# A change to a kernel

A Trainium2 kernel in raw Bass. Each change is traced through the code before it is run; then its result is given, and at the end why.

## The inputs

From the reference program:

~~~python
D_MODEL = 1024
BATCH = 1
SEQ = 256
DEPTH = 2
N_HEADS = 16
HEAD_DIM = D_MODEL // N_HEADS
Q_BLOCK = 128
POOL_WINDOWS = (2, 4, 8, 16)
N_POOL_GROUPS = len(POOL_WINDOWS)
POOL_CH = D_MODEL // N_POOL_GROUPS
N_EXPERTS = 32
N_EXPERT_GROUPS = 4
EXPERTS_PER_GROUP = N_EXPERTS // N_EXPERT_GROUPS
TOPK_GROUPS = 1
TOP_K = 2
D_FF_EXPERT = D_MODEL // 2
EXPERT_BLOCK = 256
N_MIXERS = 2
N_ATTN = (DEPTH + 1) // 2
N_POOL = DEPTH // 2
RMS_EPS = 1e-6
N_EVEN = (DEPTH + 1) // 2
N_ODD = DEPTH // 2
M_WIDTH = D_MODEL // 2
M_HEADS = 4
M_HEAD_DIM = M_WIDTH // M_HEADS
M_CONV = 4
QKV_BLOCK = 4
M_CHUNK = 64
S_WIDTH = D_MODEL // 2
S_GROUP = 16
S_GROUPS = S_WIDTH // S_GROUP
S_STATE = 64
DT_MIN = 1e-3
DT_MAX = 1e-1
IN_EVEN = 2 * M_WIDTH + S_WIDTH
MIX_EVEN = M_WIDTH + S_WIDTH
H_EXPAND = 128
H_HEADS = D_MODEL // H_EXPAND
H_WIDTH = H_HEADS * H_EXPAND
H_CHUNK = 64
IN_ODD = 4 * H_WIDTH
D_FF = -(-8 * D_MODEL // (3 * 256)) * 256
EPS = 1e-6
_drawn_inputs = setup_inputs
def setup_inputs(seed=0):
    out = dict(first_inputs(seed))
    for name, value in second_inputs(seed + 1).items():
        if name != "x":
            out[name + "_2"] = value
    return out
def setup_inputs(seed=0):
    import zlib
    import numpy as np
    out = dict(_drawn_inputs(seed))
    spreads = {}
    factors = {'ab_conv_b_2': 4.808,
     'ab_a_re_2': 200.0,
     'ab_b_glu_2': 27.221,
     'c_lb_raw_2': 7.749,
     'ab_a_im_2': 31.6,
     'ab_log_dt_2': 34.472,
     'ab_b_re_2': 43.696,
     'ab_b_im_2': 43.944,
     'ab_c_re_2': 43.12,
     'ab_c_im_2': 44.504}
    for name, (base, spread) in spreads.items():
        noise = np.random.default_rng([zlib.crc32(name.encode()), seed]).standard_normal(out[name].shape)
        drawn = base * np.exp(spread * noise) if base else spread * noise
        out[name] = __import__('jax').numpy.asarray(drawn.astype(out[name].dtype))
    for name, factor in factors.items():
        out[name] = (out[name] * factor).astype(out[name].dtype)
    return out
~~~

## The kernel

This version passes the check below. Parts that the changes do not touch are left out, as marked.

~~~python
from contextlib import ExitStack
import numpy as np
import concourse.bass as bass
from concourse import mybir
ALU = mybir.AluOpType
ACT = mybir.ActivationFunctionType
F32 = mybir.dt.float32
I32 = mybir.dt.int32
U32 = mybir.dt.uint32
AX = mybir.AxisListType
P = 128
D = 1024
S = 256
TT = S // P
KD = D // P
N_HEADS, HEAD_DIM = 16, 64
WINDOWS = (2, 4, 8, 16)
N_EXPERTS, N_GROUPS, D_FF = 32, 4, 512
GROUP = N_EXPERTS // N_GROUPS
SLOTS = 32
QUAD = P // SLOTS
FIRST_QUADS = N_EXPERTS // QUAD
MORE = 2 * S // SLOTS
QUADS = FIRST_QUADS + MORE // QUAD
M_WIDTH, M_HEADS, M_CONV = 512, 4, 4
M_DIM = M_WIDTH // M_HEADS
S_WIDTH, S_GROUPS, S_STATE, S_GROUP = 512, 32, 64, 16
S_PAIRS = S_GROUPS // 2
# ... lines 29 to 34 stand in the diff
def shape_constants():
    p = np.arange(P)[:, None]
    c = np.arange(P)[None, :]
# ... lines 38 to 43 stand in the diff
        "mask_ts": np.where(c > p, NEG, 0.0),
        "mask_st": np.where(p > c, NEG, 0.0),
        "iota": np.broadcast_to(c, (P, P)),
        "inverse_count": np.broadcast_to(
            np.stack([1.0 / np.minimum(t + 1, w) for w in WINDOWS]).reshape(1, -1), (P, 4 * S)),
# ... lines 49 to 56 stand in the diff
    at, where = 0, {}
    for name, a in parts.items():
        where[name] = (at, a.shape[1])
        at += a.shape[1]
    return np.concatenate([np.asarray(a, np.float32) for a in parts.values()], 1), where
CONSTANTS, CONSTANT_AT = shape_constants()
# ... lines 63 to 69 stand in the diff
        self.eng, self.sem, self.n = eng, sem, 0
    def __call__(self, ins):
        self.n += 1
        ins.then_inc(self.sem, 1)
        self.eng.wait_ge(self.sem, self.n)
        return ins
class WeightRing:
    def __init__(self, buffer, landed, used):
        self.buffer, self.landed, self.used = buffer, landed, used
        self.units = []
        self.landed_at = []
        self.total = [0] * RING
        self.next = 0
    def add(self, key, source, k, n, loads=1):
        slot = len(self.units) % RING
        self.total[slot] += 16 * loads
        self.units.append((key, source, k, n))
        self.landed_at.append(self.total[slot])
    def view(self, n, k, m):
        return self.buffer[:, n % RING, 0:k * m].rearrange("p (k m) -> p k m", k=k)
    def take(self, pe, key):
        n = self.next
        self.next += 1
        want, _, k, m = self.units[n]
        assert want == key, (want, key)
        pe.wait_ge(self.landed[n % RING], self.landed_at[n])
# ... lines 96 to 102 stand in the diff
        def sem(name):
            return ctx.enter_context(nc.semaphore(name))
        consts = sb("consts", [P, CONSTANTS.shape[1]])
        ring_buffer = sb("ring_buffer", [P, RING, UNIT])
        x = sb("x", [P, TT, D])
# ... lines 108 to 116 stand in the diff
        def const(name, rows=P):
            at, n = CONSTANT_AT[name]
            return consts[0:rows, at:at + n]
# ... lines 120 to 127 stand in the diff
            return cols[:, col_at[name] + i:col_at[name] + i + n]
        def carve():
            at = [0]
            def take(*shape, dt=F32):
                n = int(np.prod(shape))
                v = arena[:, at[0]:at[0] + n]
                at[0] += n
                assert at[0] <= 17 * 1024, at
                if dt is not F32:
                    v = v.bitcast(dt)
                names = "abcd"[:len(shape)]
                return v.rearrange(f"p ({' '.join(names)}) -> p {' '.join(names)}",
                                   **dict(zip(names, shape))) if len(shape) > 1 else v
            return take
        weights_landed = [sem(f"weights_landed{i}") for i in range(RING)]
        weights_used = sem("weights_used")
        stage_done = sem("stage_done")
        dve_step = sem("dve_step")
        ring = WeightRing(ring_buffer, weights_landed, weights_used)
        chain = {}
        uses = {"norm": 0, "turned norm": 0, "normed residual": 0}
# ... lines 149 to 154 stand in the diff
            for n, f in enumerate(programs[name]):
                if n:
                    eng.wait_ge(stage_done, 4 * n)
                if f is not None:
                    f(eng)
                eng.drain().then_inc(stage_done, 1)
        def release(pe):
            pe.drain().then_inc(weights_used, 1)
        def stream_units(first, last):
            def f(sp):
                for n in range(first, last):
                    _, source, k, m = ring.units[n]
                    if n >= RING:
                        sp.wait_ge(weights_used, n - RING + 1)
                    sp.dma_start(ring.view(n, k, m), source).then_inc(weights_landed[n % RING], 16)
            return f
        loaded = sem("loaded")
# ... lines 172 to 264 stand in the diff
            uses["turned norm"] += turn
            ssq, ms, rt, rstd = small[:, 0:2], small[:, 2:4], small[:, 4:6], small[:, 6:8]
            def act_(act):
                for t in range(TT):
# ... lines 269 to 274 stand in the diff
                        o, i = hT[:, k, :], ps[:, k // 2, (k % 2) * S:(k % 2 + 1) * S]
                        act.activation(o, i, ACT.Identity, scale=scale_cols[:, k:k + 1],
                                       bias=shift_cols[:, k:k + 1] if shift_cols is not None else 0.0)
            def dve_(dve):
                v = chain["dve"]
                dve.wait_ge(summed, TT * (u + 1))
                dve.tensor_scalar(ms, ssq, 1.0 / D, EPS, ALU.mult, ALU.add).then_inc(meaned, 1)
                dve.wait_ge(rooted, u + 1)
# ... lines 283 to 288 stand in the diff
                        o, i = hT[:, k, :], ps[:, k // 2, (k % 2) * S:(k % 2 + 1) * S]
                        if shift_cols is not None:
                            dve.tensor_scalar(o, i, scale_cols[:, k:k + 1], shift_cols[:, k:k + 1], ALU.mult, ALU.add)
# ... lines 292 to 297 stand in the diff
                for k in range(KD):
                    for t in range(TT):
                        ins = pe.transpose(ps[:, k // 2, (k % 2) * S + t * P:(k % 2) * S + (t + 1) * P],
                                           xn[:, t, k * P:(k + 1) * P], ident)
                    if k % 2:
                        ins.then_inc(turned, 1)
            stage(pe_, act_, dve_)
        def attention():
            w_in, w_o = A["attn_w_in"][0], A["attn_w_o"][0]
            n0 = len(ring.units)
# ... lines 308 to 317 stand in the diff
            probs = take(2, 2, S)
            probsT = take(2, 512)
# ... lines 320 to 326 left out
            bias_loaded = sem("attn_bias_loaded")
# ... lines 328 to 357 left out
            def take_projection(eng, n, copy):
                eng.wait_ge(p_ready, n + 1)
                if n < 16:
                    copy(qkT[:, n, :], ps[:, n % 8, 0:S]).then_inc(p_taken, 1)
                else:
                    c, t = divmod(n - 16, 2)
                    copy(v_tok[:, t, c * 512:(c + 1) * 512], ps[:, n % 8, :]).then_inc(p_taken, 1)
            def proj_dve(dve):
# ... lines 366 to 369 left out
                dve.wait_ge(bias_loaded, 16)
# ... lines 371 to 374 left out
            def proj_act(act):
                act.dma_start(fbias, A["attn_f_bias"].partition_broadcast(P).rearrange("p a h -> p (a h)")).then_inc(bias_loaded, 16)
# ... lines 377 to 393 left out
            def gate_pe(pe):
# ... lines 395 to 397 left out
                pe.matmul(ps[:, 0, 16:32], const("upto"), lf[:, 1, :], start=False, stop=True).then_inc(d, 1)
# ... lines 399 to 404 left out
            turned, copied, mixed, stored = sem("attn_turned"), sem("attn_copied"), sem("attn_mixed"), sem("attn_stored")
            N = 16
            def scores(pe, i):
                qt, pair = divmod(i, 8)
# ... lines 409 to 411 left out
                for j in range(2):
                    rows = slice(64 * j, 64 * j + 64)
                    bank = ps[:, 2 * (i % 2) + j, :]
# ... lines 415 to 420 left out
            def weigh(pe, i):
                qt, pair = divmod(i, 8)
# ... lines 423 to 425 left out
                for j in range(2):
                    for kt in range(qt + 1):
                        m = j * (qt + 1) + kt
                        ins = pe.transpose(ps[:, 4 + i % 2, m * P:(m + 1) * P], probs[:, i % 2, j, kt * P:(kt + 1) * P], ident)
                ins.then_inc(turned, 1)
# ... lines 431 to 443 stand in the diff
                for i in range(N + 2):
                    if i < N:
                        scores(pe, i)
                    if 1 <= i <= N:
# ... lines 448 to 453 stand in the diff
                    keys = (qt + 1) * P
                    act.wait_ge(biased, i + 1)
                    if i >= 2:
                        act.wait_ge(turned, i - 1)
                    for j in range(2):
                        act.activation(probs[:, i % 2, j, 0:keys], ps[:, 2 * (i % 2) + j, 0:keys], ACT.Exp,
# ... lines 460 to 465 stand in the diff
                        keys = (qt + 1) * P
                        dve.wait_ge(scored, i + 1)
# ... lines 468 to 486 left out
                        dve.tensor_copy(probsT[:, m % 2, 0:n], ps[:, 4 + m % 2, 0:n]).then_inc(copied, 1)
                    if 2 <= i:
# ... lines 489 to 495 stand in the diff
            ready = sem(f"{tag}_ready")
            scratch = xn
            def pe_(pe):
# ... lines 499 to 506 left out
            def dve_(dve):
                v = chain["dve"]
                for c in range(2):
                    for t in range(TT):
                        half = slice(512 * c, 512 * c + 512)
# ... lines 512 to 517 left out
        quad_signals = [sem("quad_" + n) for n in (
            "picked", "weighted", "w_turned", "w_copied", "g_ready", "u_ready", "silu_done", "prod_done", "xa_ready",
# ... lines 520 to 527 stand in the diff
            scores = take(TT, N_EXPERTS)
            sel = take(TT, N_EXPERTS)
# ... lines 530 to 533 left out
            group_f = take(TT)
            group_mask, penalty = take(TT, N_GROUPS), take(TT, N_GROUPS)
# ... lines 536 to 547 left out
            ended = take(MORE, N_EXPERTS)
# ... lines 549 to 559 left out
            def route_act(act):
                act.dma_start(router, A["router_w"].rearrange("(k p) e -> p k e", p=P)).then_inc(small_loaded, 16)
                act.dma_start(rbias, A["router_bias"].partition_broadcast(P)).then_inc(small_loaded, 16)
# ... lines 563 to 565 left out
            def route_pe(pe):
# ... lines 567 to 577 left out
                pe.matmul(ps[:, 1, 64:96], ones, member[:, 1, :], start=False, stop=True).then_inc(ranked, 1)
            def route_dve(dve):
# ... lines 580 to 590 left out
                for t in range(TT):
                    v(dve.max(top_group[:, t, :], group_score[:, t, :]))
# ... lines 593 to 599 stand in the diff
                    return a.rearrange("p t (g e) -> p t g e", g=N_GROUPS)
                wide = [P, TT, N_GROUPS, GROUP]
                v(dve.tensor_tensor(by_group(sel), by_group(sel), group_mask.unsqueeze(3).to_broadcast(wide), ALU.mult))
                v(dve.tensor_tensor(by_group(sel), by_group(sel), penalty.unsqueeze(3).to_broadcast(wide), ALU.add))
# ... lines 604 to 635 left out
                v(dve.tensor_tensor(slot_of, rank, first_slot.unsqueeze(1).to_broadcast(wide), ALU.add))
                v(dve.tensor_tensor(slot_of, slot_of, beyond, ALU.add))
                for t in range(TT):
                    for i in range(2):
# ... lines 640 to 646 stand in the diff
                dve.tensor_scalar(table[:, 0, :], block_expert, float(N_EXPERTS - 1), None, ALU.min)
                dve.tensor_scalar(quad_live[:, FIRST_QUADS:QUADS],
# ... lines 649 to 652 left out
            n0, UNITS = len(ring.units), 2 * RING
# ... lines 654 to 658 left out
            def load_experts(sp):
                def half(u, j, expert):
# ... lines 661 to 663 left out
                    rows = slice((phase % 2) * k * P, (phase % 2 + 1) * k * P)
                    source = w[bass.ds(expert, 1), rows, :].rearrange("a (k p) n -> p (a k) n", p=P)
                    return ring_buffer[:, (n0 + u) % RING, j * 2048:(j + 1) * 2048].rearrange("p (k n) -> p k n", k=k), source
                def load(u, j, i, expert, **cond):
                    if j == 0:
                        sp.wait_ge(weights_used, n0 + u - RING + 1 + UNITS * i)
                    to, source = half(u, j, expert)
                    sp.dma_start(to, source, **cond).then_inc(weights_landed[(n0 + u) % RING], 16)
# ... lines 672 to 675 left out
                sp.wait_ge(table_ready, r0)
                with sp.Fori(0, QUADS - FIRST_QUADS) as i:
                    quad_is_live = sp.value_load(quad_live[0:1, bass.ds(i + FIRST_QUADS, 1)], min_val=0, max_val=1)
                    with sp.If(quad_is_live > 0):
                        at = [bass.ds(QUAD * i + j, 1) for j in range(QUAD)]
# ... lines 681 to 686 left out
                    with sp.Else():
                        sp.wait_ge(weights_used, n0 + UNITS * FIRST_QUADS + UNITS * i)
                        for slot in range(RING):
                            sp.drain().then_inc(weights_landed[slot], 64)
# ... lines 691 to 696 left out
            def each_quad(eng, quad, signals, frees_units=False, steps=0):
                with eng.Fori(0, QUADS) as i:
# ... lines 699 to 701 left out
                    with eng.Else():
                        for s in signals:
                            eng.drain().then_inc(s, 1)
                        if frees_units:
                            for slot in range(RING):
                                eng.wait_ge(weights_landed[slot], base[slot] + 64 + 64 * i)
                            eng.drain().then_inc(weights_used, UNITS)
                        if steps:
                            eng.drain().then_inc(quad_step, steps)
            def gather(pe, n):
                for k in range(KD):
                    for t in range(TT):
                        ins = pe.matmul(ps[:, BXA + k // 4, (k % 4) * P:(k % 4 + 1) * P], xn[:, t, k * P:(k + 1) * P],
                                        pick[:, t, :], start=(t == 0), stop=(t == TT - 1))
                        if n is not None and k == 0 and t == 0:
                            ins.then_inc(weights_used, 1)
# ... lines 718 to 720 left out
            def quads_pe(pe):
# ... lines 722 to 730 left out
                def up(i, u0, bank, ready):
                    for phase in range(2):
                        halves = [w.rearrange("p (k n) -> p k n", k=4) for h in range(2) for w in unit(i, u0 + 2 * phase + h)]
                        for k in range(4):
                            for j in range(QUAD):
# ... lines 736 to 738 left out
                                if k == 3 and (j == 1 or j == 3 and phase == 0):
                                    ins.then_inc(weights_used, 1)
                                if u0 == 4 and phase == k == j == 0:
                                    ins.then_inc(weights_used, 1)
                    ins.then_inc(ready, 1)
                def quad(i):
# ... lines 745 to 762 left out
                    for phase in range(2):
                        halves = [w.rearrange("p (k n) -> p k n", k=2) for h in range(2) for w in unit(i, 8 + 2 * phase + h)]
                        for half, (bank, ready) in enumerate(((BU, ya_ready), (BG, yb_ready))):
                            for k in range(2):
                                for j in range(QUAD):
# ... lines 768 to 771 left out
                                    if half == k == 1 and (j == 1 or j == 3 and phase == 0):
                                        ins.then_inc(weights_used, 1)
                            if phase:
                                ins.then_inc(ready, 1)
                    for half, taken in enumerate((ya_taken, yb_taken)):
                        pe.wait_ge(taken, j0 + i + 2)
                        for t in range(TT):
                            ins = pe.matmul(ps[:, 2 * half + t, :], pick_wT[:, t, :], y[:, half * 512:(half + 1) * 512],
                                            start=False, stop=False, skip_group_check=True)
                            if half == 0 and t == 0:
                                ins.then_inc(weights_used, 1)
# ... lines 783 to 791 left out
            def quads_act(act):
# ... lines 793 to 798 left out
                def quad(i):
# ... lines 800 to 807 left out
                    act.copy(y[:, 0:512], ps[:, BU, :]).then_inc(ya_taken, 1)
                each_quad(act, quad, (silu_done, xb_taken, ya_taken))
            def quads_dve(dve):
                shape = [P, TT, P]
# ... lines 812 to 816 left out
                def build(count):
                    for n, a in enumerate((part, part2)):
                        step(dve.tensor_tensor(a, slot, dest[:, :, n:n + 1].to_broadcast(shape), ALU.is_equal), count + n + 1)
                    dve.tensor_tensor(pick, part, part2, ALU.add).then_inc(picked, 1)
                    for n, a in enumerate((part, part2)):
                        step(dve.tensor_tensor(a, a, gate[:, :, n:n + 1].to_broadcast(shape), ALU.mult), count + n + 3)
                    dve.tensor_tensor(pick_w, part, part2, ALU.add).then_inc(weighted, 1)
# ... lines 824 to 860 left out
        def pooling():
# ... lines 862 to 864 left out
            PAD = 16
# ... lines 866 to 869 left out
            def act_(act):
                act.dma_start(row_scale, A["pool_scale"][0].partition_broadcast(P)).then_inc(scale_loaded, 16)
            def pe_(pe):
# ... lines 873 to 881 left out
            def dve_(dve):
# ... lines 883 to 885 left out
                for g, window in enumerate(WINDOWS):
                    h = hT[:, 2 * g:2 * g + 2, :]
                    v(dve.tensor_copy(sums[0][:, :, PAD:], h))
                    step, at = 1, 0
                    while step < window:
                        v(dve.tensor_tensor(sums[1 - at][:, :, PAD:], sums[at][:, :, PAD:],
                                            sums[at][:, :, PAD - step:PAD + S - step], ALU.add))
                        step, at = 2 * step, 1 - at
# ... lines 894 to 896 left out
                    dve.tensor_tensor(pooledT[:, 2 * g:2 * g + 2, :], sums[at][:, :, PAD:], h, ALU.subtract).then_inc(pooled, 1)
# ... lines 898 to 908 left out
        def final_norm():
# ... lines 910 to 912 left out
            def act_(act):
                act.dma_start(row_gain, A["norm_final_g"].partition_broadcast(P)).then_inc(loaded_g, 16)
            def dve_(dve):
# ... lines 916 to 920 left out
        def normed_residual(ready, ready0, gain_row):
# ... lines 922 to 926 left out
            def act_(act):
                act.wait_ge(ready, ready0 + 4)
                act.dma_start(row_gain, gain_row.partition_broadcast(P)).then_inc(gain_loaded, 16)
                for half in range(2):
                    for t in range(TT):
                        act.activation(xn[:, t, 512 * half:512 * half + 512], ps[:, 2 * half + t, :], ACT.Square,
                                       accum_out=ssq[:, 2 * half + t:2 * half + t + 1]).then_inc(summed, 1)
                act.wait_ge(meaned, u + 1)
                act.activation(rt, ms, ACT.Sqrt).then_inc(rooted, 1)
            def dve_(dve):
# ... lines 937 to 939 left out
                dve.tensor_scalar(ms, ms, 1.0 / D, EPS, ALU.mult, ALU.add).then_inc(meaned, 1)
# ... lines 941 to 950 left out
        def project_out(tag, fT, gain_row):
            ready = sem(f"{tag}_ready")
            def pe_(pe):
# ... lines 954 to 961 left out
            act_, dve_ = normed_residual(ready, 0, gain_row)
            stage(pe_, act_, dve_)
        ffn_signals = [sem(f"ffn_{n}") for n in ("up_ready", "silu_done", "act_ready", "ready")]
        def feed_forward(layer):
            norm(col("norm_g_2", 32 * layer + 16, 8))
            w1, w3, w2 = A["ffn_w1_2"][layer], A["ffn_w3_2"][layer], A["ffn_w2_2"][layer]
            FT = F_FF // P
            chunks = [(c, min(512, F_FF - c)) for c in range(0, F_FF, 512)]
            rows = [(r, min(4, FT - r)) for r in range(0, FT, 4)]
            n0 = len(ring.units)
# ... lines 972 to 982 left out
            def pe_(pe):
                f = 0
                for c, n in chunks:
# ... lines 986 to 996 left out
                    pe.drain().then_inc(weights_used, 2)
# ... lines 998 to 1009 left out
            def act_(act):
                for f in range(FT):
                    act.wait_ge(up_ready, f0 + f + 1)
                    if f >= 2:
                        act.wait_ge(act_ready, f0 + f - 1)
                    act.activation(silu[:, f % 2, :], ps[:, f % 8, 0:S], ACT.Silu).then_inc(silu_done, 1)
                act_after(act)
            def dve_(dve):
# ... lines 1018 to 1027 left out
        def mixer_ab():
            norm(col("norm_g_2", 0, 8))
            n0 = len(ring.units)
# ... lines 1031 to 1040 left out
            PAD = M_CONV - 1
# ... lines 1042 to 1049 left out
            spread = take(3, 4, P)
# ... lines 1051 to 1074 left out
            def proj_dve(dve):
# ... lines 1076 to 1092 left out
                for n in range(3):
                    shape = [P, 4, 32, 4]
# ... lines 1095 to 1098 left out
            conv_done, qkv_ready, v_ready, taken_q, taken_v, gates_ready = (
# ... lines 1100 to 1103 left out
            def qkv_pe(pe):
                pe.wait_ge(conv_done, 1)
                for n in range(12):
# ... lines 1107 to 1109 left out
                    source = xcT[:, c, :] if which < 2 else xm[:, c, PAD:PAD + S]
# ... lines 1111 to 1221 left out
            def heads_dve(dve):
                v = chain["dve"]
                def finish(h):
                    dve.wait_ge(num_ready, h + 1)
                    o = ps[:, 4 + h % 2, :].rearrange("p (t n) -> p t n", t=TT)
                    d, r = den[:, h, :, 0], den[:, h, :, 1]
                    v(dve.tensor_copy(r, o[:, :, M_DIM]))
                    v(dve.scalar_tensor_tensor(out=d, in0=r, scalar=-1.0, in1=r, op0=ALU.mult, op1=ALU.max))
                    v(dve.tensor_tensor(d, d, m_tok[:, :, h], ALU.max))
                    v(dve.reciprocal(r, d))
                    for t in range(TT):
                        ins = dve.tensor_scalar(h_tok[:, t, h, :], o[:, t, 0:M_DIM], r[:, t:t + 1], None, ALU.mult)
                    ins.then_inc(num_taken, 1)
# ... lines 1235 to 1294 left out
            c_wide = sinT[:, 0:4, :].rearrange("p (a b) s -> p a (b s)", a=2)
# ... lines 1296 to 1298 left out
            R = S_PAIRS
# ... lines 1300 to 1321 left out
            def s5_dve(dve):
# ... lines 1323 to 1355 left out
                shape = [P, R, S_GROUP]
# ... lines 1357 to 1366 left out
                        v(dve.tensor_scalar(wide[:, :, g, :], bb[:, n], const("half")[:, g:g + 1], None, ALU.mult))
# ... lines 1368 to 1384 left out
                while m < S:
                    shape = [P, R, m]
# ... lines 1387 to 1419 left out
            def quarter_pe(pe):
                def states(c):
                    if c:
                        pe.wait_ge(bu_taken, c)
                    for q in range(4):
                        rows = slice(32 * q, 32 * q + 32)
# ... lines 1426 to 1487 left out
            def glu_act(act):
                for n in range(4):
                    act.wait_ge(glu_ready, n + 1)
                    act.activation(sig[:, n, :], ps[:, n, 0:S], ACT.Sigmoid, bias=col("ab_b_glu_2", n)).then_inc(sig_ready, 1)
# ... lines 1492 to 1500 left out
        def mixer_c():
            norm(col("norm_g_2", 32, 8))
            n0 = len(ring.units)
# ... lines 1504 to 1509 left out
            qT, kT, v_tok, gT, b = (take(8, S), take(8, S), take(TT, D), take(8, S), take(8, S))
# ... lines 1511 to 1546 left out
            def proj_act(act):
# ... lines 1548 to 1550 left out
                for n in by_act:
                    kind, i = tiles[n]
# ... lines 1553 to 1555 left out
            def proj_dve(dve):
# ... lines 1557 to 1574 left out
                for n in by_dve:
                    _, i = tiles[n]
                    dve.wait_ge(ready, n + 1)
                    c, t = divmod(i, 2)
                    dve.tensor_copy(v_tok[:, t, c * 512:(c + 1) * 512], ps[:, n % 8, :]).then_inc(taken_d, 1)
# ... lines 1580 to 1623 left out
            def heads_pe(pe):
# ... lines 1625 to 1635 left out
                def second(h):
# ... lines 1637 to 1640 left out
                    for c, (bank, at) in enumerate(((4, 0), (5, 0), (4, P))):
                        rows = slice(64 * (c % 2), 64 * (c % 2) + 64)
# ... lines 1643 to 1663 left out
            def heads_act(act):
                for h in range(8):
# ... lines 1666 to 1668 left out
                    act.copy(k_tok[:, h % 2], ps[:, h % 2, 0:S].rearrange("p (t c) -> p t c", t=TT)).then_inc(k_taken, 1)
# ... lines 1670 to 1680 left out
            def heads_dve(dve):
                v = chain["dve"]
                def finish(h):
                    dve.wait_ge(o_summed, h + 1)
                    dve.tensor_copy(xn[:, :, h * P:(h + 1) * P], ps[:, 6 + h % 2, 0:S].rearrange("p (t c) -> p t c", t=TT))\
                        .then_inc(o_taken, 1)
# ... lines 1687 to 1707 left out
            def out_dve(dve):
# ... lines 1709 to 1712 left out
                for t in range(TT):
                    o = xn[:, t, :].rearrange("p (h c) -> p h c", h=8)
                    dve.tensor_tensor(o, o, rstd[:, t, :].unsqueeze(2).to_broadcast([P, 8, P]), ALU.mult).then_inc(o_scaled, 1)
                for bank in range(4):
                    dve.wait_ge(oT_ready, bank + 1)
# ... lines 1718 to 1722 left out
            def out_pe(pe):
                pe.wait_ge(o_scaled, 2)
                for k in range(KD):
                    for t in range(TT):
                        ins = pe.transpose(ps[:, k // 2, (k % 2) * S + t * P:(k % 2) * S + (t + 1) * P],
                                           xn[:, t, k * P:(k + 1) * P], ident)
                    if k % 2:
# ... lines 1730 to 1745 stand in the diff
            elif name == "final":
                final_norm()
            elif name == "mixer_ab":
                mixer_ab()
            elif name == "ffn0":
                feed_forward(0)
            elif name == "mixer_c":
# ... lines 1753 to 1758 stand in the diff
        @block.sync
        def _(sp):
            for step in stream:
                step(sp)
            sp.wait_ge(stage_done, 4 * n_stages)
            sp.dma_start(out[0].rearrange("(t p) d -> p t d", p=P), x[:, :, :]).then_inc(out_written, 16)
            sp.wait_ge(out_written, 16)
        @block.tensor
        def _(pe):
            run_stages("pe", pe)
        @block.scalar
        def _(act):
            run_stages("act", act)
        @block.vector
        def _(dve):
# ... lines 1774 to 1776 left out
        def _(pool):
            run_stages("pool", pool)
STAGES = ["layer0", "moe0", "layer1", "moe1", "final", "mixer_ab", "ffn0", "mixer_c", "ffn1"]
INPUTS = [
    "x", "c", "norm_mix_g", "norm_ffn_g", "ada_w", "ada_b", "attn_w_in", "attn_f_bias", "attn_w_o", "pool_w",
    "pool_scale", "router_w", "router_bias", "exp_w1", "exp_w3", "exp_w2", "norm_final_g", "norm_g_2",
    "ab_w_in_2", "ab_conv_w_2", "ab_conv_b_2", "ab_wq_2", "ab_wk_2", "ab_wv_2", "ab_w_if_2", "ab_b_if_2",
    "ab_mh_gain_2", "ab_skip_2", "ab_a_re_2", "ab_a_im_2", "ab_log_dt_2", "ab_b_re_2", "ab_b_im_2",
# ... lines 1785 to 1802 stand in the diff
~~~

## The check

Each version is built for the chip and then run in the instruction-level simulator with its race detector on. The run must end, and the outputs must be finite and agree with the reference within bounds. A version can fail by a data race, a semaphore race, a deadlock, NaN or inf, wrong values, a read of memory that it has not written, or a refusal by the build. The simulator fills memory that was never written with NaN and refuses most reads of bytes that still belong to an earlier tile.

## Change 1, to the kernel above

~~~diff
--- before.py
+++ after.py
@@ -29,6 +29,7 @@
 H_HEADS, H_CHUNK = 8, 64
 F_FF = 2816
 EPS = 1e-6
+STAGE_NAMES = []
 NEG = -1e30
 UNIT = 4096
 RING = 6
@@ -38,6 +39,7 @@
     t = np.arange(S)
     parts = {
         "ident": np.eye(P),
+        "chunk_rows": np.arange(P)[:, None] % (P // 4) == np.arange(12),
         "ones": np.ones((P, P)),
         "upto": (p <= c),
         "before": (p < c),
@@ -49,8 +51,6 @@
         "quads": (np.repeat(np.arange(32), 4)[None, :] == p // 4),
         "half": (np.arange(2)[None, :] == p // 64),
         "odd16": (np.arange(2)[None, :] == (p // 16) % 2),
-        "iota4": np.broadcast_to(np.arange(4), (P, 4)),
-        "iota16": np.broadcast_to(np.arange(MORE), (P, MORE)),
         "restart": np.broadcast_to((t % H_CHUNK != 0), (P, S)),
         "bits_chunk": ((p // H_CHUNK == c // H_CHUNK) & (p <= c)),
     }
@@ -63,7 +63,7 @@
 VECTORS = [
     ("norm_mix_g", 16), ("norm_ffn_g", 16), ("c", 8), ("ab_conv_w_2", 16), ("ab_conv_b_2", 4),
     ("ab_mh_gain_2", 4), ("ab_skip_2", 4), ("ab_d_2", 4), ("ab_b_glu_2", 4), ("c_g_gain_2", 8),
-    ("c_lb_raw_2", 16), ("norm_g_2", 64),
+    ("c_lb_raw_2", 16), ("norm_g_2", 64), ("ada_b", 96),
 ]
 class Chain:
     def __init__(self, eng, sem):
@@ -96,7 +96,7 @@
         return self.view(n, k, m)
 def columns(w, c0, n):
     return w[:, c0:c0 + n].rearrange("(k p) n -> p k n", p=P)
-def build_program(nc, A, out):
+def build_program(nc, A, out, stages, probe):
     with ExitStack() as ctx:
         def sb(name, shape, dt=F32):
             return ctx.enter_context(nc.sbuf_tensor(name, shape, dt))
@@ -108,9 +108,9 @@
         xn = sb("xn", [P, TT, D])
         hT = sb("hT", [P, KD, S])
         arena = sb("arena", [P, 17 * 1024])
-        cols = sb("cols", [P, 256])
-        mod = sb("mod", [P, 6, KD])
-        gain = sb("gain", [P, 2, KD])
+        cols = sb("cols", [P, 3 * P])
+        mod = sb("mod", [P, 2, 6, KD])
+        gain = sb("gain", [P, 2, 2, KD])
         gates = sb("gates", [P, 2, D])
         small = sb("small", [P, 64])
         ps = ctx.enter_context(nc.psum_tensor("ps", [P, 8, 512], F32))
@@ -120,8 +120,8 @@
         ident, ones = const("ident"), const("ones")
         col_at, n = {}, 0
         for name, rows in VECTORS:
-            if name == "norm_g_2":
-                n = P
+            if n % P + rows > P:
+                n += P - n % P
             col_at[name] = n
             n += rows
         def col(name, i, n=1):
@@ -149,6 +149,7 @@
         programs = {"pe": [], "act": [], "dve": [], "pool": []}
         stream = []
         def stage(pe=None, act=None, dve=None, pool=None):
+            STAGE_NAMES.append(next(f for f in (pe, act, dve) if f).__qualname__.split(".")[-3])
             for name, f in (("pe", pe), ("act", act), ("dve", dve), ("pool", pool)):
                 programs[name].append(f)
         def run_stages(name, eng):
@@ -172,93 +173,92 @@
         rows_turned, cols_ready = sem("rows_turned"), sem("cols_ready")
         rows_cleared = sem("rows_cleared")
         take = carve()
-        vector_rows = take(2, P)
-        n_loads = 2 + len(VECTORS)
-        def start_act(act):
-            act.wait_ge(rows_cleared, 1)
-            act.dma_start(consts[:, :], A["consts"]).then_inc(loaded, 16)
-            act.dma_start(x[:, :, :], A["x"][0].rearrange("(t p) d -> p t d", p=P)).then_inc(loaded, 16)
-            for name, rows in VECTORS:
+        vector_rows = take(3, P)
+        def load_vectors(eng, names):
+            for name, rows in names:
                 a = A[name]
                 flat = a.rearrange(" ".join("abcd"[:len(a.shape)]) + " -> (" + " ".join("abcd"[:len(a.shape)]) + ")")
                 at = col_at[name]
-                act.dma_start(vector_rows[at % P:at % P + rows, at // P, :],
+                eng.dma_start(vector_rows[at % P:at % P + rows, at // P, :],
                               flat.rearrange("(r n) -> r n", n=P)).then_inc(loaded, 16)
+        half = len(VECTORS) // 2
+        n_loads = 2 + len(VECTORS)
+        def start_sp(sp):
+            sp.dma_start(consts[:, :], A["consts"]).then_inc(loaded, 16)
+            sp.wait_ge(rows_cleared, 1)
+            load_vectors(sp, VECTORS[:half])
+        stream.append(start_sp)
+        def start_act(act):
+            act.dma_start(x[:, :, :], A["x"][0].rearrange("(t p) d -> p t d", p=P)).then_inc(loaded, 16)
+            act.wait_ge(rows_cleared, 1)
+            load_vectors(act, VECTORS[half:])
             act.wait_ge(cols_ready, 1)
             act.activation(col("c", 0, 8), col("c", 0, 8), ACT.Silu)
         def start_pe(pe):
             pe.wait_ge(loaded, 16 * n_loads)
-            for j in range(2):
+            for j in range(3):
                 pe.transpose(ps[:, 0, j * P:(j + 1) * P], vector_rows[:, j, :], ident).then_inc(rows_turned, 1)
         def start_dve(dve):
-            v = chain["dve"]
             dve.memset(vector_rows[:, :, :], 0.0).then_inc(rows_cleared, 1)
-            dve.wait_ge(rows_turned, 2)
-            dve.tensor_copy(cols[:, :], ps[:, 0, 0:2 * P]).then_inc(cols_ready, 1)
+            dve.wait_ge(rows_turned, 3)
+            dve.tensor_copy(cols[:, :], ps[:, 0, 0:3 * P]).then_inc(cols_ready, 1)
         stage(start_pe, start_act, start_dve)
-        conditioning_signals = [sem(f"cond_{n}") for n in ("row_ready", "row_taken", "cols_turned", "c_ready", "bias_loaded")]
+        c_spread, mod_summed, mod_rows_copied, mod_turned, gates_ready = (
+            sem(f"cond_{n}") for n in ("c_spread", "mod_summed", "mod_rows_copied", "mod_turned", "gates_ready"))
+        CHUNKS = 12
+        def conditioning_steps(layer, take, bank):
+            n0 = len(ring.units)
+            for n in range(CHUNKS):
+                ring.add(("ada", layer, n), columns(A["ada_w"][layer], 512 * n, 512), KD, 512)
+            stream.append(stream_units(n0, len(ring.units)))
+            WIDE = P // 4
+            spread_c = take(KD, 2 * WIDE)
+            rows = take(512)
+            def spread(dve):
+                v = chain["dve"]
+                v(dve.memset(spread_c, 0.0))
+                dve.tensor_copy(spread_c[:, :, WIDE - 1], col("c", 0, 8)).then_inc(c_spread, 1)
+            def chunk(pe, n):
+                w = ring.take(pe, ("ada", layer, n))
+                if n == 0:
+                    pe.wait_ge(c_spread, layer + 1)
+                for k in range(KD):
+                    g = k % 4
+                    ins = pe.matmul(ps[g * WIDE:(g + 1) * WIDE, bank, :], spread_c[:, k, WIDE - 1 - n:2 * WIDE - 1 - n], w[:, k, :],
+                                    start=(n == 0 and k < 4), stop=(n == CHUNKS - 1 and k >= 4), skip_group_check=True)
+                if n == CHUNKS - 1:
+                    release(pe)
+                    pe.drain().then_inc(mod_summed, 1)
+                    pe.wait_ge(mod_rows_copied, layer + 1)
+                    for j in range(4):
+                        ins = pe.matmul(ps[:, bank, CHUNKS * j:CHUNKS * (j + 1)], rows[:, j * P:(j + 1) * P], const("chunk_rows"),
+                                        start=True, stop=True)
+                    ins.then_inc(mod_turned, 1)
+                else:
+                    release(pe)
+            def finish(dve):
+                v = chain["dve"]
+                dve.wait_ge(mod_summed, layer + 1)
+                dve.tensor_copy(rows, ps[:, bank, :]).then_inc(mod_rows_copied, 1)
+                dve.wait_ge(mod_turned, layer + 1)
+                v(dve.tensor_tensor(mod[:, layer].rearrange("p i k -> p (i k)").rearrange("p (n j) -> p n j", j=4),
+                                    ps[:, bank, 0:4 * CHUNKS].rearrange("p (j n) -> p n j", j=4),
+                                    col("ada_b", 48 * layer, 48).rearrange("p (n j) -> p n j", j=4), ALU.add))
+                for j, name in enumerate(("norm_mix_g", "norm_ffn_g")):
+                    dve.scalar_tensor_tensor(out=gain[:, layer, j, :], in0=mod[:, layer, 3 * j + 1, :], scalar=1.0,
+                                             in1=col(name, 8 * layer, 8), op0=ALU.add, op1=ALU.mult)
+            return spread, chunk, finish
         def conditioning(layer):
-            n0 = len(ring.units)
-            for c in range(12):
-                ring.add(("ada", layer, c), columns(A["ada_w"][layer], 512 * c, 512), KD, 512)
-            stream.append(stream_units(n0, len(ring.units)))
-            row_ready, row_taken, cols_turned, c_ready, bias_loaded = conditioning_signals
-            chunks0, turns0 = 12 * layer, 8 * layer
-            take = carve()
-            c_wide = take(KD, P)
-            bias_rows = take(512)
-            rows = take(2, 512)
-            def turn(pe, c, m):
-                pe.wait_ge(row_taken, chunks0 + c + 1)
-                for j in range(4):
-                    ins = pe.matmul(ps[:, 4, 4 * m + j:4 * m + j + 1], rows[:, m % 2, j * P:(j + 1) * P],
-                                    ident[:, 0:1], start=True, stop=True)
-                ins.then_inc(cols_turned, 1)
-            def act_(act):
-                act.dma_start(bias_rows[0:12, :], A["ada_b"][layer].rearrange("(c n) -> c n", n=512)).then_inc(bias_loaded, 16)
+            spread, chunk, finish = conditioning_steps(layer, carve(), 0)
             def pe_(pe):
-                m = 0
-                pe.wait_ge(c_ready, layer + 1)
-                pe.wait_ge(bias_loaded, 16 * (layer + 1))
-                for c in range(12):
-                    w = ring.take(pe, ("ada", layer, c))
-                    if c >= 2:
-                        pe.wait_ge(row_taken, chunks0 + c - 1)
-                    bank = ps[:, c % 2, :]
-                    for k in range(KD):
-                        ins = pe.matmul(bank, c_wide[:, k, :], w[:, k, :], start=(k == 0), stop=False)
-                    ins.then_inc(weights_used, 1)
-                    pe.matmul(bank, ident[0:12, c:c + 1].to_broadcast([12, P]), bias_rows[0:12, :],
-                              start=False, stop=True).then_inc(row_ready, 1)
-                    if c >= 1 and (c - 1) % 6 < 4:
-                        turn(pe, c - 1, m)
-                        m += 1
+                for n in range(CHUNKS):
+                    chunk(pe, n)
             def dve_(dve):
-                v = chain["dve"]
-                m = 0
-                for k in range(KD):
-                    ins = dve.tensor_scalar(c_wide[:, k, :], ones, col("c", k), None, ALU.mult)
-                ins.then_inc(c_ready, 1)
-                for c in range(12):
-                    dve.wait_ge(row_ready, chunks0 + c + 1)
-                    if c % 6 < 4:
-                        if m >= 2:
-                            dve.wait_ge(cols_turned, turns0 + m - 1)
-                        dve.tensor_copy(rows[:, m % 2, :], ps[:, c % 2, :]).then_inc(row_taken, 1)
-                        m += 1
-                    else:
-                        g = gates[:, c // 6, :]
-                        dve.tensor_copy(g[:, (c % 2) * 512:(c % 2 + 1) * 512], ps[:, c % 2, :]).then_inc(row_taken, 1)
-                dve.wait_ge(cols_turned, turns0 + 8)
-                for j, (i, source) in enumerate(((0, 0), (1, 8), (3, 16), (4, 24))):
-                    ins = dve.tensor_copy(mod[:, i, :], ps[:, 4, source:source + 8])
-                v(ins)
-                for j, name in enumerate(("norm_mix_g", "norm_ffn_g")):
-                    dve.scalar_tensor_tensor(out=gain[:, j, :], in0=mod[:, 3 * j + 1, :], scalar=1.0,
-                                             in1=col(name, 8 * layer, 8), op0=ALU.add, op1=ALU.mult)
-            stage(pe_, act_, dve_)
+                spread(dve)
+                finish(dve)
+            stage(pe_, None, dve_)
         norm_signals = [sem(f"norm_{n}") for n in ("summed", "meaned", "rooted", "scaled", "turned")]
-        def norm( scale_cols, shift_cols=None, turn=True):
+        def norm(scale_cols, shift_cols=None, turn=True, gates_of=None):
             summed, meaned, rooted, scaled, turned = norm_signals
             u, turns = uses["norm"], uses["turned norm"]
             uses["norm"] += 1
@@ -269,6 +269,9 @@
                     act.activation(xn[:, t, :], x[:, t, :], ACT.Square, accum_out=ssq[:, t:t + 1]).then_inc(summed, 1)
                 act.wait_ge(meaned, u + 1)
                 act.activation(rt, ms, ACT.Sqrt).then_inc(rooted, 1)
+                if gates_of is not None:
+                    act.wait_ge(gates_ready, 2 * gates_of + 1)
+                    act.copy(gates[:, 0, :].rearrange("p (b n) -> p b n", b=2), ps[:, 4:6, :])
                 if turn:
                     for k in (2, 3, 6, 7):
                         act.wait_ge(turned, 4 * turns + k // 2 + 1)
@@ -283,6 +286,9 @@
                 v(dve.reciprocal(rstd, rt))
                 for t in range(TT):
                     dve.tensor_scalar(xn[:, t, :], x[:, t, :], rstd[:, t:t + 1], None, ALU.mult).then_inc(scaled, 1)
+                if gates_of is not None:
+                    dve.wait_ge(gates_ready, 2 * gates_of + 2)
+                    dve.tensor_copy(gates[:, 1, :].rearrange("p (b n) -> p b n", b=2), ps[:, 6:8, :])
                 if turn:
                     for k in (0, 1, 4, 5):
                         dve.wait_ge(turned, 4 * turns + k // 2 + 1)
@@ -292,6 +298,13 @@
                         else:
                             dve.tensor_scalar(o, i, scale_cols[:, k:k + 1], None, ALU.mult)
             def pe_(pe):
+                if gates_of is not None:
+                    for g in range(2):
+                        for k in range(KD):
+                            ins = pe.matmul(ps[:, 4 + 2 * g + k // 4, (k % 4) * P:(k % 4 + 1) * P],
+                                            mod[:, gates_of, 3 * g + 2, k:k + 1].to_broadcast([P, P]), ident,
+                                            start=True, stop=True)
+                        ins.then_inc(gates_ready, 1)
                 if not turn:
                     return
                 pe.wait_ge(scaled, TT * (u + 1))
@@ -308,10 +321,13 @@
             for c in range(6):
                 ring.add(("attn_in", c), columns(w_in, 512 * c, 512), KD, 512)
             ring.add(("attn_f",), columns(w_in, 3 * D, N_HEADS), KD, N_HEADS)
+            stream.append(stream_units(n0, len(ring.units)))
+            take = carve()
+            spread_c, condition_chunk, condition_finish = conditioning_steps(1, take, 7)
+            n0 = len(ring.units)
             for c in range(2):
                 ring.add(("attn_out", c), columns(w_o, 512 * c, 512), KD, 512)
             stream.append(stream_units(n0, len(ring.units)))
-            take = carve()
             qkT = take(16, S)
             v_tok = take(TT, D)
             oT = take(KD, S)
@@ -431,13 +447,13 @@
             def mix(pe, i):
                 qt, pair = divmod(i, 8)
                 pe.wait_ge(copied, i + 1)
-                if i >= 2:
-                    pe.wait_ge(stored, i - 1)
+                if i >= 1:
+                    pe.wait_ge(stored, i)
                 for j in range(2):
                     h = 2 * pair + j
                     for kt in range(qt + 1):
                         m = j * (qt + 1) + kt
-                        ins = pe.matmul(ps[64 * j:64 * j + 64, 6 + i % 2, 0:P], v_tok[:, kt, h * 64:(h + 1) * 64],
+                        ins = pe.matmul(ps[64 * j:64 * j + 64, 6, 0:P], v_tok[:, kt, h * 64:(h + 1) * 64],
                                         probsT[:, i % 2, m * P:(m + 1) * P], start=(kt == 0), stop=(kt == qt))
                 ins.then_inc(mixed, 1)
             def heads_pe(pe):
@@ -448,6 +464,8 @@
                         weigh(pe, i - 1)
                     if 2 <= i:
                         mix(pe, i - 2)
+                    if 1 <= i <= CHUNKS:
+                        condition_chunk(pe, i - 1)
             def heads_act(act):
                 for i in range(N):
                     qt, pair = divmod(i, 8)
@@ -460,6 +478,7 @@
                                        scale=0.125, bias=nb[:, i, j:j + 1], accum_out=rs[:, i, j:j + 1]).then_inc(exped, 1)
             def heads_dve(dve):
                 v = chain["dve"]
+                spread_c(dve)
                 for i in range(N + 2):
                     if i < N:
                         qt, pair = divmod(i, 8)
@@ -489,7 +508,8 @@
                         m = i - 2
                         qt, pair = divmod(m, 8)
                         dve.wait_ge(mixed, m + 1)
-                        dve.tensor_copy(oT[:, pair, qt * P:(qt + 1) * P], ps[:, 6 + m % 2, 0:P]).then_inc(stored, 1)
+                        dve.tensor_copy(oT[:, pair, qt * P:(qt + 1) * P], ps[:, 6, 0:P]).then_inc(stored, 1)
+                condition_finish(dve)
             stage(heads_pe, heads_act, heads_dve)
             gated_output("attn_out", oT, gates[:, 0, :])
         def gated_output(tag, fT, gate):
@@ -520,8 +540,8 @@
             "xb_ready", "xa_taken", "xb_taken", "p_turned", "p_copied", "ya_ready", "yb_ready", "ya_taken", "yb_taken",
             "combined", "step")]
         def experts(layer):
-            norm(gain[:, 1, :], mod[:, 3, :])
-            G, H = gain[:, 1, :], mod[:, 3, :]
+            norm(gain[:, layer, 1, :], mod[:, layer, 3, :])
+            G, H = gain[:, layer, 1, :], mod[:, layer, 3, :]
             take = carve()
             router = take(KD, N_EXPERTS)
             rbias = take(N_EXPERTS)
@@ -593,7 +613,7 @@
                     v(dve.max_index(group_at[:, t, :], top_group[:, t, :], group_score[:, t, :]))
                 v(dve.tensor_copy(group_f, group_at[:, :, 0]))
                 for t in range(TT):
-                    ins = dve.tensor_scalar(group_mask[:, t, :], const("iota4"), group_f[:, t:t + 1], None, ALU.is_equal)
+                    ins = dve.tensor_scalar(group_mask[:, t, :], const("iota")[:, 0:4], group_f[:, t:t + 1], None, ALU.is_equal)
                 v(ins)
                 v(dve.tensor_scalar(penalty, group_mask, -NEG, NEG, ALU.mult, ALU.add))
                 def by_group(a):
@@ -640,7 +660,7 @@
                         v(dve.tensor_tensor_reduce(junk, hot[:, t, i, :], slot_of[:, t, :], 1.0, 0.0, ALU.mult, ALU.add,
                                                    dest[:, t, i:i + 1]))
                 shape = [P, MORE, N_EXPERTS]
-                v(dve.tensor_tensor(ended, const("iota16").unsqueeze(2).to_broadcast(shape),
+                v(dve.tensor_tensor(ended, const("iota")[:, 0:MORE].unsqueeze(2).to_broadcast(shape),
                                     more_end.unsqueeze(1).to_broadcast(shape), ALU.is_ge))
                 v(dve.tensor_reduce(block_expert, ended, AX.X, ALU.add))
                 v(dve.memset(quad_live, 1))
@@ -1730,16 +1750,15 @@
                         ins.then_inc(oT_ready, 1)
             stage(out_pe, out_act, out_dve)
             project_out("c_out", hT, A["norm_g_2"][1, 1])
-        for name in STAGES:
+        for name in stages:
             if name == "layer0":
                 conditioning(0)
-                norm(gain[:, 0, :], mod[:, 0, :])
+                norm(gain[:, 0, 0, :], mod[:, 0, 0, :], gates_of=0)
                 attention()
             elif name == "moe0":
                 experts(0)
             elif name == "layer1":
-                conditioning(1)
-                norm(gain[:, 0, :], mod[:, 0, :])
+                norm(gain[:, 1, 0, :], mod[:, 1, 0, :], gates_of=1)
                 pooling()
             elif name == "moe1":
                 experts(1)
@@ -1753,6 +1772,12 @@
                 mixer_c()
             elif name == "ffn1":
                 feed_forward(1)
+            elif name == "cond0":
+                conditioning(0)
+                norm(gain[:, 0, 0, :], mod[:, 0, 0, :], gates_of=0)
+            elif name == "cond1":
+                conditioning(1)
+                norm(gain[:, 1, 0, :], mod[:, 1, 0, :], gates_of=1)
         out_written = sem("out_written")
         n_stages = len(programs["pe"])
         block = ctx.enter_context(nc.Block())
@@ -1785,18 +1810,23 @@
     "ab_c_re_2", "ab_c_im_2", "ab_d_2", "ab_w_glu_2", "ab_b_glu_2", "ab_w_out_2", "c_w_in_2", "c_lb_raw_2",
     "c_g_gain_2", "c_w_out_2", "ffn_w1_2", "ffn_w3_2", "ffn_w2_2",
 ]
-def kernel(**inputs):
+def build(inputs, stages=STAGES, override=None, probes=()):
     import concourse.bacc as bacc
-    from concourse.bass_utils import run_bass_kernel_spmd
     nc = bacc.Bacc("TRN2", target_bir_lowering=False, num_devices=1)
     arrays, aps = {}, {}
     for name in INPUTS:
         a = np.ascontiguousarray(inputs[name])
+        if override is not None and name in override:
+            a = np.ascontiguousarray(override[name])
         arrays[f"in_{name}"] = a
         aps[name] = nc.dram_tensor(f"in_{name}", a.shape, mybir.dt.from_np(a.dtype), kind="ExternalInput").ap()
     arrays["in_consts"] = CONSTANTS
-    aps["consts"] = nc.dram_tensor("in_consts", CONSTANTS.shape, mybir.dt.float32, kind="ExternalInput").ap()
-    out = nc.dram_tensor("out", (1, S, D), mybir.dt.float32, kind="ExternalOutput").ap()
-    build_program(nc, aps, out)
+    aps["consts"] = nc.dram_tensor("in_consts", CONSTANTS.shape, F32, kind="ExternalInput").ap()
+    out = nc.dram_tensor("out", (1, S, D), F32, kind="ExternalOutput").ap()
+    build_program(nc, aps, out, stages, probes)
+    return nc, arrays, ["out"]
+def kernel(**inputs):
+    from concourse.bass_utils import run_bass_kernel_spmd
+    nc, arrays, _ = build(inputs)
     r = run_bass_kernel_spmd(nc, [arrays], core_ids=[0])
     return r.results[0]["out"]
~~~

### Trace

1. Hunks in the diff's order.
 - Constants: `chunk_rows` [128, 12] in, `iota4`/`iota16` out; `STAGE_NAMES` is a list.
 - `VECTORS` gains `ada_b` (96 rows). `cols` becomes 384 wide, `mod` and `gain` gain a layer axis, and `col_at` rounds up to 128.
 - `stage` appends a name.
 - Start: three row blocks; loads split over SP and ACT; `loaded`, `rows_cleared`, `rows_turned`.
 - Conditioning: `spread`, `chunk`, `finish`, one bank, semaphores `c_spread`, `mod_summed`, `mod_rows_copied`, `mod_turned`, `gates_ready`.
 - `norm`: gates built in banks 4 to 7.
 - Attention: the 12 layer-1 units enter the ring between `attn_f` and `attn_out`; `mix` uses bank 6 only; `condition_chunk` runs inside `heads_pe`, on bank 7; `condition_finish` ends `heads_dve`.
 - Experts: indexed by layer, `const("iota")` slices. `layer1` drops `conditioning(1)`. Build function split.

2. SBUF space, in bytes per partition. Constant columns: 7·128 + 12 + 1024 + 128 + 2 + 2 + 256 + 128 = 2448, so 9792 B. Ring 98304, x, xn, hT and gates 8192 each, arena 69632, cols 1536, mod 384, gain 128, small 256. The sum is 212800, against about 208 KiB. It just fits among the tensors printed; any allocated in left-out lines cannot be counted. The arena in `attention` grows by 512 + 512 floats; its full sum lies in left-out lines.

3. Are the vector positions right? The first eleven names total 100 rows; `norm_g_2` would end at 164, so it moves to 128..192; `ada_b` has 64 + 96 = 160 > 128, so it moves to 256..352. That is block 2, rows 0..95. `for j in range(3)` turns all three blocks and the copy takes 384 columns of one 512-column bank. Unused rows are zero from the memset.

4. Start ordering. Both `sp.wait_ge(rows_cleared, 1)` and `act.wait_ge(rows_cleared, 1)` stand before the vector DMAs. The DMAs count 1 + 6 on SP and 1 + 7 on ACT, 15 in all, and `n_loads` = 2 + 13. Two queues share `loaded`, but the only printed wait asks for the whole total, which agrees with what the Trainium skill states on DMA completion: only the full count means all data landed.

5. `conditioning(0)` by hand, bank 0. `spread` zeroes 8×64 columns, `v` waits, and column 31 gets silu(c). For chunk n the slice `31-n : 63-n` puts c at column n of 32. With g = k % 4, output partitions 32g..32g+31 are one quadrant. At n = 0, k < 4 each quadrant gets one start; later matmuls add. All 128 partitions of the bank are written, so `rows` holds no unwritten value. On PSUM accumulation the skill says a first matmul clears bits per bank and written quadrant, so four starts in four quadrants do not disturb each other.

6. The turn: `rows[:, j*P:(j+1)*P]` against `chunk_rows` sums partitions g·32 + n over g, giving out[p, 12j + n] = value 512n + 128j + p. The read `(j n) -> p n j` puts it at 4n + j, and `col("ada_b", 48 * layer, 48)` is indexed alike.
 Does it complete in layer 0? PE releases unit 11, increments `mod_summed` to 1 and waits `mod_rows_copied` ≥ 1. DVE runs `spread(dve)` then `finish(dve)`, with nothing between, so the copy happens and PE goes on. The wait pair is sound in this setting.

7. `norm(..., gates_of=0)`: lhsT is `mod[:, 0, 3g+2, k]` broadcast over 128 columns, rhs the identity, so each row of the bank holds the gate. ACT waits `gates_ready` 1 and reads banks 4, 5; DVE waits 2 and reads 6, 7. PE is then in banks 6, 7 while ACT reads 4, 5, and later transposes write banks 0 to 3: disjoint.

8. Ring order in `attention`: six `attn_in`, one `attn_f`, twelve `ada`, two `attn_out`. The chunks sit in the heads stage and `gated_output` follows, so the `want == key` order can hold; the takes of `attn_f` are in left-out lines. Each chunk releases one unit.

9. `mix` on one bank. `if i >= 1: pe.wait_ge(stored, i)`: mix(1) wants stored 1, given by DVE in its trip 2 (m = 0) after `mixed` ≥ 1. PE reaches mix(1) in its trip 3, and mix(0) was issued in trip 2. No cycle arises from this wait, and banks 6 and 7 no longer overlap.

10. The heads loop with chunks. PE trip i does scores(i), weigh(i-1), mix(i-2), then `if 1 <= i <= CHUNKS: condition_chunk(pe, i - 1)`. Trip 1: chunk 0, waiting `c_spread` ≥ 2; `spread_c(dve)` is the first thing in `heads_dve`, so it is met. Trip 6: chunk 5, the take of its unit, matmuls and release only. Trip 12: scores(12), weigh(11), mix(10), then chunk 11, the last one.
 What does chunk 11 wait for? The branch `if n == CHUNKS - 1` runs `pe.wait_ge(mod_rows_copied, layer + 1)`, with layer = 1, so ≥ 2.

11. Who gives the second increment? Only `dve.tensor_copy(rows, ps[:, bank, :]).then_inc(mod_rows_copied, 1)` in `finish`; the first came in `conditioning(0)`. For layer 1 it is `condition_finish(dve)`, placed after `for i in range(N + 2)`, whose trips run to i = 17.
 Can DVE get there? In its trip 13, m = 11 and it executes `dve.wait_ge(mixed, m + 1)`, that is ≥ 12. `ins.then_inc(mixed, 1)` stands once at the end of mix. PE has issued mix(0) to mix(10), so `mixed` is 11. mix(11) belongs to PE trip 13, behind the stopped wait in PE's stream. Earlier still in that trip, `dve.wait_ge(scored, i + 1)` wants 14 while scores(13) is also unissued.
 So PE waits for the copy after DVE's loop, and DVE's loop waits for PE's trip 13. No other engine increments `mod_rows_copied` or `mixed` in the printed lines. This is a cycle on every schedule.

12. Remaining places. The `iota` slices hold 0..3 and 0..15, as the removed constants did. `experts` indexes `gain` and `mod` by layer. `stage` takes `split(".")[-3]`; `build_program.<locals>.start_pe` has three parts, so the index exists. None fails before the heads stage.

13. Ranking. Space is tight but the printed tensors fit. Layer 0's conditioning and norm run through. The first certain fault is in the attention heads: at PE trip 12 the last chunk's wait for `mod_rows_copied` ≥ 2 can be met only after DVE has passed trips 13 to 17, which need PE. The forecast is a deadlock.

Verdict before the run: it deadlocks (chance of passing: 3 in 100).

### Result

The version deadlocked.

~~~text
DeadlockException: Deadlock detected!
simulate(): machine quiescent with 46 timeline(s) still parked — deadlock:
  core 0 I-1788: parked on SemWait { wait: SyncWait { sync_type: semaphore, id: 115, ant_name: Some("cond_mod_rows_copied"), wait_mode: sem_ge_imm, wait_value: Some(2), wait_reg: None }, receive_overhead_ns: 29 }
  core 0 I-190: parked on SemWait { wait: SyncWait { sync_type: semaphore, id: 106, ant_name: Some("weights_used"), wait_mode: sem_ge_reg, wait_value: None, wait_reg: Some("SP_tmp_187") }, receive_overhead_ns: 0 }
  core 0 I-4522: parked on SemWait { wait: SyncWait { sync_type: semaphore, id: 167, ant_name: Some("attn_biased"), wait_mode: sem_ge_imm, wait_value: Some(14), wait_reg: None }, receive_overhead_ns: 4 }
[cut]
~~~

## Trying a fix

Step 11 of the trace found this cycle. `cond_mod_rows_copied` at 2 is the last chunk's wait for layer 1, and `attn_biased` at 14 is ACT's wait at i = 13. The turn has to follow PE's heads loop. The message is cut after three waits.

~~~diff
--- before.py
+++ after.py
@@ -230,11 +230,12 @@
                     release(pe)
                     pe.drain().then_inc(mod_summed, 1)
-                    pe.wait_ge(mod_rows_copied, layer + 1)
-                    for j in range(4):
-                        ins = pe.matmul(ps[:, bank, CHUNKS * j:CHUNKS * (j + 1)], rows[:, j * P:(j + 1) * P], const("chunk_rows"),
-                                        start=True, stop=True)
-                    ins.then_inc(mod_turned, 1)
                 else:
                     release(pe)
+            def turn(pe):
+                pe.wait_ge(mod_rows_copied, layer + 1)
+                for j in range(4):
+                    ins = pe.matmul(ps[:, bank, CHUNKS * j:CHUNKS * (j + 1)], rows[:, j * P:(j + 1) * P], const("chunk_rows"),
+                                    start=True, stop=True)
+                ins.then_inc(mod_turned, 1)
             def finish(dve):
                 v = chain["dve"]
@@ -248,10 +249,11 @@
                     dve.scalar_tensor_tensor(out=gain[:, layer, j, :], in0=mod[:, layer, 3 * j + 1, :], scalar=1.0,
                                              in1=col(name, 8 * layer, 8), op0=ALU.add, op1=ALU.mult)
-            return spread, chunk, finish
+            return spread, chunk, turn, finish
         def conditioning(layer):
-            spread, chunk, finish = conditioning_steps(layer, carve(), 0)
+            spread, chunk, turn, finish = conditioning_steps(layer, carve(), 0)
             def pe_(pe):
                 for n in range(CHUNKS):
                     chunk(pe, n)
+                turn(pe)
             def dve_(dve):
                 spread(dve)
@@ -324,5 +326,5 @@
             stream.append(stream_units(n0, len(ring.units)))
             take = carve()
-            spread_c, condition_chunk, condition_finish = conditioning_steps(1, take, 7)
+            spread_c, condition_chunk, condition_turn, condition_finish = conditioning_steps(1, take, 7)
             n0 = len(ring.units)
             for c in range(2):
@@ -467,4 +469,5 @@
                     if 1 <= i <= CHUNKS:
                         condition_chunk(pe, i - 1)
+                condition_turn(pe)
             def heads_act(act):
                 for i in range(N):
~~~

PE now issues scores, weigh and mix through trip 17 before it waits for the copy, so DVE can leave its loop, copy `rows` and release the turn. Bank 7 stays unused by the printed heads code meanwhile, and `mod_summed` still follows the last chunk. Layer 0 keeps its order. No space or count changes. The remaining risk is a later fault, in the experts or the layer 1 gates, that the deadlock hid. Chance of passing: 88 in 100.

The patched version passed the check.

The run confirms the forecast: with the turn behind PE's head loop the heads stage completes and the outputs agree, and no later fault appeared in the experts or the layer 1 gates. This cures the fault. The chunks still overlap the heads; the four turning matmuls of layer 1 follow trip 17, because DVE copies `rows` only after its own loop, so nothing of the change is given up. The turn had to leave PE's loop only because that copy stayed there: a copy at the end of DVE's trip 12 would have broken the same cycle. The patched version was not run on a chip.

## Why change 1 failed

The deciding rule is the code's own order of waits. Each engine runs its stream in order, so a wait may stand inside a loop shared with another engine only if that engine can give the increment without a later trip of the waiting one.

Before the change, `conditioning(1)` was a stage of its own. Its DVE copies stood in a loop over the same twelve chunks, and no attention work lay between them.

A chip would hang too (not run): the Trainium skill's page on debugging hangs lists unsatisfiable semaphore waits as a cause.

The trace in hindsight. The forecast of the trace was right, and step 11 decided it. Recounted: 2448 columns, 212800 bytes, 100 vector rows before `norm_g_2`, 15 loads, last trip 17. Step 8 rested on left-out lines for the `attn_f` take, and step 2 on printed tensors only; the patched version, which leaves both as they were, settles the ring order and the space for the simulator.

To carry over. When work is interleaved into another engine loop, check each wait in its last piece: if the increment comes after the partner engine's whole loop, and that loop needs later trips of this engine, the two deadlock.
